# A change to a kernel

A Trainium2 kernel in Tile. Each change is traced through the code before it is run; then its result is given, and at the end why.

## The inputs

From the reference program:

~~~python
D_MODEL = 1024
BATCH = 1
SEQ = 2048
DEPTH = 1
HEAD_DIM = 64
N_Q_HEADS = 8
N_KV_HEADS = 2
GQ = N_Q_HEADS // N_KV_HEADS
WINDOW = 128
BLOCK = 128
ROPE_THETA = 10000.0
D_A = N_Q_HEADS * HEAD_DIM
D_KV = N_KV_HEADS * HEAD_DIM
CHUNK = 128
N_GROUPS = 4
D_B = D_MODEL // 2
GROUP_W = D_B // N_GROUPS
EPS = 1e-6
NEG = -1e30
SPLIT_SIZES = [D_A, D_KV, D_KV, D_A,
               D_B, D_B, D_B,
               2 * D_MODEL]
SPLIT_IDX = [int(s) for s in np.cumsum(SPLIT_SIZES)[:-1]]
D_IN = int(sum(SPLIT_SIZES))
kernel_name = "hybrid_swa_sink_gmlp_gated_block"
_drawn_inputs = setup_inputs
def setup_inputs(seed: int = 0) -> dict:
    key = jax.random.key(seed)
    ks = jax.random.split(key, 18)
    f32 = jnp.float32
    nrm = lambda k, shape, s: jax.random.normal(k, shape, f32) * s
    x = jax.random.normal(ks[0], (BATCH, SEQ, D_MODEL), f32)
    c = jax.random.normal(ks[1], (BATCH, D_MODEL), f32)
    positions = jnp.broadcast_to(jnp.arange(SEQ, dtype=jnp.int32), (BATCH, SEQ))
    return {
        "x": x,
        "c": c,
        "positions": positions,
        "w_ada": nrm(ks[2], (DEPTH, D_MODEL, 3 * D_MODEL), 0.5 * D_MODEL ** -0.5),
        "b_ada": nrm(ks[3], (DEPTH, 3 * D_MODEL), 0.02),
        "g_pre": 1.0 + nrm(ks[4], (DEPTH, D_MODEL), 0.05),
        "g_post": 1.0 + nrm(ks[5], (DEPTH, D_MODEL), 0.05),
        "w_in": nrm(ks[6], (DEPTH, D_MODEL, D_IN), D_MODEL ** -0.5),
        "sinks": nrm(ks[7], (DEPTH, N_Q_HEADS), 1.0),
        "ln_v_g": 1.0 + nrm(ks[8], (DEPTH, D_B), 0.05),
        "ln_v_b": nrm(ks[9], (DEPTH, D_B), 0.02),
        "w_s": nrm(ks[10], (DEPTH, N_GROUPS, CHUNK, CHUNK), CHUNK ** -0.5),
        "b_s": 1.0 + nrm(ks[11], (DEPTH, N_GROUPS, CHUNK), 0.1),
        "w_proj_a": nrm(ks[12], (DEPTH, D_A, D_MODEL), D_A ** -0.5),
        "w_proj_b": nrm(ks[13], (DEPTH, D_B, D_MODEL), D_B ** -0.5),
        "w_out": nrm(ks[14], (DEPTH, D_MODEL, D_MODEL), D_MODEL ** -0.5),
    }
def setup_inputs(seed=0):
    import zlib
    import numpy as np
    out = dict(_drawn_inputs(seed))
    spreads = {}
    factors = {'g_post': 3.502, 'sinks': 37.504, 'ln_v_g': 8.0, 'ln_v_b': 35.317, 'b_s': 2.746}
    for name, (base, spread) in spreads.items():
        noise = np.random.default_rng([zlib.crc32(name.encode()), seed]).standard_normal(out[name].shape)
        drawn = base * np.exp(spread * noise) if base else spread * noise
        out[name] = __import__('jax').numpy.asarray(drawn.astype(out[name].dtype))
    for name, factor in factors.items():
        out[name] = (out[name] * factor).astype(out[name].dtype)
    return out
~~~

## The kernel

This version passes the check below.

~~~python
import math
from contextlib import ExitStack
import concourse.bass as bass
import concourse.tile as tile
from concourse import mybir
from concourse._compat import with_exitstack
F32 = mybir.dt.float32
F32R = mybir.dt.float32r
I32 = mybir.dt.int32
AF = mybir.ActivationFunctionType
ALU = mybir.AluOpType
AX = mybir.AxisListType
P = 128
D = 1024
KT = D // P
SEQ = 2048
TG = 512
NG = SEQ // TG
TT = TG // P
NEG = -1e30
EPS = 1e-6
SM = 0.125
MAGIC = 12582912.0
C_C, C_BSH, C_BSC, C_GPRE, C_LNG, C_LNB, C_INV, C_SGN = 0, 8, 16, 24, 32, 36, 40, 41
NCOL = 42
def _pieces(v, bits):
    hi = round(v * 2.0**bits) / 2.0**bits
    return hi, v - hi
TWO_PI = 2.0 * math.pi
D1 = math.remainder(2.0**22, TWO_PI)
D0 = math.remainder(2.0**12, TWO_PI)
D1A, D1B = _pieces(D1, 11)
D0A, D0B = _pieces(D0, 11)
P1, P2 = _pieces(TWO_PI, 11)
@with_exitstack
def hybrid_block(ctx: ExitStack, tc: tile.TileContext, xt, x, wss, wgate, wB, wA, wF, wP, wO,
                 colc, rowc, bs, sinks, ws, pos, consts, mcp, out):
    nc = tc.nc
    act, dve, pool, pe = nc.scalar, nc.vector, nc.gpsimd, nc.tensor
    cp = ctx.enter_context(tc.tile_pool(name="cp", bufs=1))
    wp = ctx.enter_context(tc.tile_pool(name="wp", bufs=3))
    hp = ctx.enter_context(tc.tile_pool(name="hp", bufs=16))
    sp = ctx.enter_context(tc.tile_pool(name="sp", bufs=8))
    tp = ctx.enter_context(tc.tile_pool(name="tp", bufs=4))
    xp = ctx.enter_context(tc.tile_pool(name="xp", bufs=2))
    mp = ctx.enter_context(tc.tile_pool(name="mp", bufs=4))
    ps = ctx.enter_context(tc.tile_pool(name="ps", bufs=6, space=bass.MemoryType.PSUM))
    pS = ctx.enter_context(tc.tile_pool(name="pS", bufs=1, space=bass.MemoryType.PSUM))
    uid = [0]
    def nm(s):
        uid[0] += 1
        return f"{s}_{uid[0]}"
    def const(shape, name, dt=F32):
        return cp.tile(shape, dt, tag=name, name=name)
    def big(tag, dt=F32):
        pl = hp if tag == "h" else (tp if tag in ("u", "z", "t") else sp)
        return pl.tile([P, TG], dt, tag=tag, name=nm(tag))
    def small(n, tag):
        return mp.tile([P, n], F32, tag=tag, name=nm(tag))
    def bank():
        return ps.tile([P, 512], F32, tag="g", name=nm("g"))
    col = const([P, NCOL], "col")
    nc.sync.dma_start(col, colc)
    x_t = {}
    def load_x(g, tt):
        t = xp.tile([P, D], F32, tag="x", name=nm("x"))
        nc.sync.dma_start(t, x[g * TT + tt])
        return t
    cst = const([P, 3 * P], "cst")
    nc.scalar.dma_start(cst, consts)
    ident, mC, mP = cst[:, 0:P], cst[:, P : 2 * P], cst[:, 2 * P : 3 * P]
    mcpt = const([P, P], "mcpt", I32)
    nc.scalar.dma_start(mcpt, mcp)
    snk = const([P, 16], "snk")
    nc.scalar.dma_start(snk, sinks.broadcast_to([P, 16]))
    ones = const([P, P], "ones")
    dve.memset(ones, 1.0)
    nhalf = const([P, 4], "nhalf")
    dve.memset(nhalf, -0.5)
    neg = const([P, 1], "neg")
    pool.memset(neg, NEG)
    snk8 = const([P, 16], "snk8")
    dve.tensor_scalar(out=snk8, in0=snk, scalar1=1.0 / SM, scalar2=None, op0=ALU.mult)
    def pow_rstd(dst, src, scale):
        n = src.shape[1]
        v = small(n, "pw")
        pool.tensor_scalar(out=v, in0=src, scalar1=scale, scalar2=EPS, op0=ALU.mult, op1=ALU.add)
        pool.tensor_tensor(out=dst, in0=v, in1=nhalf[:, :n], op=ALU.pow)
    blocks = []
    for g in range(NG):
        blocks += [(wB[kt], 768) for kt in range(KT)]
        for hf in range(2):
            blocks += [(wA[hf][:, a * 320 : b * 320], (b - a) * 320) for a, b in ((0, 3), (3, 6), (6, 8))]
        n = 0
        for _ in range(11):
            blocks.append((wF[n], D))
            n += 1
        for j in range(KT):
            blocks += [(wF[n], D), (wF[n + 1], D), (wP[j], D)]
            n += 2
        blocks += [(wO[hf, kp], D) for hf in range(2) for kp in range(4)]
    raws, convs = {}, {}
    st = {"fetch": 0, "conv": 0, "get": 0}
    def w_fetch():
        i = st["fetch"]
        if i >= len(blocks):
            return
        src, n = blocks[i]
        r = wp.tile([P, D], F32, tag="wr", name=nm("wr"))
        nc.sync.dma_start(r[:, :n], src)
        raws[i] = r
        st["fetch"] += 1
    def w_conv():
        i = st["conv"]
        if i >= len(blocks):
            return
        n = blocks[i][1]
        r = raws.pop(i)
        hi = wp.tile([P, D], F32R, tag="wh", name=nm("wh"))
        lo = wp.tile([P, D], F32R, tag="wl", name=nm("wl"))
        act.copy(hi[:, :n], r[:, :n])
        dve.tensor_tensor(out=lo[:, :n], in0=r[:, :n], in1=hi[:, :n].bitcast(F32), op=ALU.subtract)
        convs[i] = (hi, lo)
        st["conv"] += 1
    def w_get():
        i = st["get"]
        while st["fetch"] < min(len(blocks), i + 5):
            if st["fetch"] >= st["conv"] + 3:
                w_conv()
            w_fetch()
        while st["conv"] < min(len(blocks), i + 3):
            w_conv()
        st["get"] += 1
        return convs.pop(i)
    def mm3(o, a, b, first, last):
        pe.matmul(o, a[0], b[0], start=first, stop=False)
        pe.matmul(o, a[0], b[1], start=False, stop=False)
        pe.matmul(o, a[1], b[0], start=False, stop=last)
    def split(src, dst_h, dst_l):
        act.copy(dst_h, src)
        dve.tensor_tensor(out=dst_l, in0=src, in1=dst_h.bitcast(F32), op=ALU.subtract)
    A = const([P, KT], "A")
    SH = const([P, KT], "SH")
    def h_stats(g):
        ss = small(TT, "ss")
        for tt in range(TT):
            xt_ = load_x(g, tt)
            act.activation(out=xt_, in_=xt_, func=AF.Square, accum_out=ss[:, tt : tt + 1])
        rs = small(TT, "rs")
        pow_rstd(rs, ss, 1.0 / D)
        rb = bank()
        for tt in range(TT):
            pe.matmul(rb[:, tt * P : (tt + 1) * P], rs[:, tt : tt + 1].broadcast_to([P, P]), ident,
                      start=True, stop=True)
        rbs = big("t")
        act.copy(rbs, rb)
        return rbs
    def h_load(g, kt):
        t = big("z")
        nc.sync.dma_start(t, xt[g, kt])
        return t
    def h_tile(kt, xk, rbs):
        dve.scalar_tensor_tensor(out=xk, in0=xk, scalar=A[:, kt : kt + 1], in1=rbs, op0=ALU.mult, op1=ALU.mult)
        hi = big("h", F32R)
        lo = big("h", F32R)
        act.activation(out=hi, in_=xk, func=AF.Identity, bias=SH[:, kt : kt + 1], scale=1.0)
        dve.scalar_tensor_tensor(out=lo, in0=xk, scalar=SH[:, kt : kt + 1], in1=hi.bitcast(F32),
                                 op0=ALU.add, op1=ALU.subtract)
        return hi, lo
    th = small(KT, "cth")
    cact = const([P, KT], "cact")
    act.activation(out=th, in_=col[:, C_C : C_C + KT], func=AF.Tanh, scale=0.5)
    dve.scalar_tensor_tensor(out=cact, in0=th, scalar=1.0, in1=col[:, C_C : C_C + KT], op0=ALU.add, op1=ALU.mult)
    dve.tensor_scalar(out=cact, in0=cact, scalar1=0.5, scalar2=None, op0=ALU.mult)
    rbs0 = h_stats(0)
    h_cur = []
    adatags = ("ya", "yb", "mA", "mB")
    for kt in range(KT):
        xk = h_load(0, kt)
        acc = tp.tile([P, 2 * P], F32, tag="acc", name=nm("acc"), bufs=2)
        for q in range(4):
            w = big(adatags[(kt * 4 + q) % 4])
            nc.sync.dma_start(w, wss[kt][:, q * 512 : (q + 1) * 512])
            for e in range(2):
                kk = 2 * q + e
                src = w[:, e * 256 : (e + 1) * 256]
                sc = cact[:, kk : kk + 1]
                if kk == 0:
                    dve.tensor_scalar(out=acc, in0=src, scalar1=sc, scalar2=None, op0=ALU.mult)
                else:
                    dve.scalar_tensor_tensor(out=acc, in0=src, scalar=sc, in1=acc, op0=ALU.mult, op1=ALU.add)
        pa = pS.tile([P, 2, 512], F32, tag="s", name=nm("s"))
        pe.matmul(pa[:, 0, 0:2], acc[:, 0:P], ones[:, 0:2], start=True, stop=True)
        pe.matmul(pa[:, 0, 2:4], acc[:, P : 2 * P], ones[:, 0:2], start=True, stop=True)
        dve.tensor_scalar(out=SH[:, kt : kt + 1], in0=pa[:, 0, 0:1], scalar1=col[:, C_BSH + kt : C_BSH + kt + 1],
                          scalar2=None, op0=ALU.add)
        dve.tensor_scalar(out=A[:, kt : kt + 1], in0=pa[:, 0, 2:3], scalar1=col[:, C_BSC + kt : C_BSC + kt + 1],
                          scalar2=1.0, op0=ALU.add, op1=ALU.add)
        dve.tensor_tensor(out=A[:, kt : kt + 1], in0=A[:, kt : kt + 1], in1=col[:, C_GPRE + kt : C_GPRE + kt + 1],
                          op=ALU.mult)
        h_cur.append(h_tile(kt, xk, rbs0))
        if kt < 2:
            w_fetch()
    kst = [[const([P, 5 * P], f"k{kv}{s}", F32R) for s in range(2)] for kv in range(2)]
    V = const([P, 5, P], "V")
    dve.memset(V[:, 0, :], 0.0)
    zz = tp.tile([P, P], F32, tag="acc", name=nm("acc"), bufs=2)
    pool.memset(zz, 0.0)
    for kv in range(2):
        for s in range(2):
            act.copy(kst[kv][s][:, 0:P], zz)
    vn = const([P, TT, 512], "vn")
    wT = const([P, 4, P], "wT")
    Tt = const([P, 4, P], "Tt")
    gg = const([P, D], "gg")
    cosT = const([P, TG], "cosT")
    sinT = const([P, TG], "sinT")
    Ct = const([P, TG], "Ct")
    St = const([P, TG], "St")
    def setup_rope():
        pi_ = sp.tile([P, TG], I32, tag="ya", name=nm("ya"))
        for g in range(NG):
            nc.gpsimd.dma_start(pi_[32 * g : 32 * (g + 1), :], pos[g : g + 1, :].broadcast_to([32, TG]))
        a, n1, r, n0, s = big("ya"), big("ya"), big("ya"), big("ya"), big("ya")
        def tsc(o, i, s1, op0, s2=None, op1=None):
            if op1 is None:
                dve.tensor_scalar(out=o, in0=i, scalar1=s1, scalar2=None, op0=op0)
            else:
                dve.tensor_scalar(out=o, in0=i, scalar1=s1, scalar2=s2, op0=op0, op1=op1)
        def stt(o, i, sc, i1):
            dve.scalar_tensor_tensor(out=o, in0=i, scalar=sc, in1=i1, op0=ALU.mult, op1=ALU.add)
        dve.tensor_copy(a, pi_)
        tsc(a, a, col[:, C_INV : C_INV + 1], ALU.mult)
        tsc(n1, a, 2.0**-22, ALU.mult, MAGIC, ALU.add)
        tsc(n1, n1, -MAGIC, ALU.add)
        stt(r, n1, -(2.0**22), a)
        tsc(n0, r, 2.0**-12, ALU.mult, MAGIC, ALU.add)
        tsc(n0, n0, -MAGIC, ALU.add)
        stt(r, n0, -(2.0**12), r)
        tsc(a, r, MAGIC * 2.0**-11, ALU.add)
        tsc(a, a, -MAGIC * 2.0**-11, ALU.add)
        dve.tensor_tensor(out=r, in0=r, in1=a, op=ALU.subtract)
        stt(s, n1, D1A, a)
        stt(s, n0, D0A, s)
        stt(r, n1, D1B, r)
        stt(r, n0, D0B, r)
        dve.tensor_tensor(out=a, in0=s, in1=r, op=ALU.add)
        tsc(a, a, 1.0 / TWO_PI, ALU.mult, MAGIC, ALU.add)
        tsc(a, a, -MAGIC, ALU.add)
        stt(s, a, -P1, s)
        stt(r, a, -P2, r)
        dve.tensor_tensor(out=r, in0=s, in1=r, op=ALU.add)
        tsc(r, r, 3.1415925, ALU.min, -3.1415925, ALU.max)
        act.activation(out=sinT, in_=r, func=AF.Sin)
        tsc(a, r, -1.0, ALU.mult)
        dve.tensor_tensor(out=a, in0=a, in1=r, op=ALU.max)
        tsc(a, a, -1.0, ALU.mult, math.pi / 2, ALU.add)
        act.activation(out=cosT, in_=a, func=AF.Sin)
    def load_rope(g):
        for r in range(4):
            nc.gpsimd.dma_start(Ct[32 * r : 32 * (r + 1), :], cosT[32 * g : 32 * (g + 1), :])
            nc.gpsimd.dma_start(St[32 * r : 32 * (r + 1), :], sinT[32 * g : 32 * (g + 1), :])
    def setup_sgu():
        nc.gpsimd.dma_start(wT, ws)
        pool.affine_select(out=wT, in_=wT, pattern=[[0, 4], [1, P]], compare_op=ALU.is_ge, fill=0.0,
                           base=0, channel_multiplier=-1)
        rw = bank()
        pe.matmul(rw, ones, wT.rearrange("p g t -> p (g t)"), start=True, stop=True)
        nc.gpsimd.dma_start(Tt.rearrange("p g t -> p (g t)"), bs.broadcast_to([P, 512]))
        for g in range(4):
            dve.scalar_tensor_tensor(out=Tt[:, g, :], in0=rw[:, g * P : (g + 1) * P],
                                     scalar=col[:, C_LNB + g : C_LNB + g + 1], in1=Tt[:, g, :],
                                     op0=ALU.mult, op1=ALU.add)
    def setup_gate():
        for i in range(16):
            kk, hf = i // 2, i % 2
            w = big("mB")
            nc.sync.dma_start(w, wgate[kk][:, hf * 512 : (hf + 1) * 512])
            o = gg[:, hf * 512 : (hf + 1) * 512]
            if kk == 0:
                dve.tensor_scalar(out=o, in0=w, scalar1=cact[:, 0:1], scalar2=None, op0=ALU.mult)
            else:
                dve.scalar_tensor_tensor(out=o, in0=w, scalar=cact[:, kk : kk + 1], in1=o, op0=ALU.mult, op1=ALU.add)
        bg = xp.tile([P, D], F32, tag="x", name=nm("x"))
        gp = xp.tile([P, D], F32, tag="x", name=nm("x"))
        nc.gpsimd.dma_start(bg, rowc[0:1, :].broadcast_to([P, D]))
        nc.gpsimd.dma_start(gp, rowc[1:2, :].broadcast_to([P, D]))
        for hf in range(2):
            o = gg[:, hf * 512 : (hf + 1) * 512]
            b = bank()
            pe.matmul(b, ones, o, start=True, stop=True)
            dve.tensor_tensor(out=o, in0=b, in1=bg[:, hf * 512 : (hf + 1) * 512], op=ALU.add)
            dve.tensor_tensor(out=o, in0=o, in1=gp[:, hf * 512 : (hf + 1) * 512], op=ALU.mult)
    def feat_unit(h, mid=None):
        hi, lo = w_get()
        b = bank()
        for kt in range(KT):
            sl = slice(kt * P, (kt + 1) * P)
            mm3(b, (hi[:, sl], lo[:, sl]), h[kt], kt == 0, kt == KT - 1)
            if mid is not None and kt == KT // 2 - 1:
                mid()
        return b
    def silu2(b, dst):
        t = big("t")
        act.activation(out=t, in_=b, func=AF.Tanh, scale=0.5)
        dve.scalar_tensor_tensor(out=dst, in0=t, scalar=1.0, in1=b, op0=ALU.add, op1=ALU.mult)
    def rope(raw, rot):
        dve.tensor_tensor(out=raw, in0=raw, in1=Ct, op=ALU.mult)
        dve.scalar_tensor_tensor(out=rot, in0=rot, scalar=col[:, C_SGN : C_SGN + 1], in1=St, op0=ALU.mult, op1=ALU.mult)
        dve.tensor_tensor(out=raw, in0=raw, in1=rot, op=ALU.add)
    def rotate(raw):
        rot = big("yb")
        for r in range(4):
            s = r ^ 1
            nc.gpsimd.dma_start(rot[32 * r : 32 * (r + 1), :], raw[32 * s : 32 * (s + 1), :])
        return rot
    def group(g, h):
        load_rope(g)
        if g > 0:
            for kv in range(2):
                for s in range(2):
                    act.copy(kst[kv][s][:, 0:P], kst[kv][s][:, 4 * P : 5 * P].bitcast(F32))
            act.copy(V[:, 0, :], V[:, 4, :])
        accs = [bank() for _ in range(6)]
        for kt in range(KT):
            hi, lo = w_get()
            for i in range(6):
                sl = slice(i * P, (i + 1) * P)
                mm3(accs[i], (hi[:, sl], lo[:, sl]), h[kt], kt == 0, kt == KT - 1)
        raws_ = []
        for i in range(5):
            r = big("ya")
            if i % 2 == 0:
                act.copy(r, accs[i])
            else:
                dve.tensor_copy(r, accs[i])
            raws_.append((r, rotate(r)))
        u = [big("u")]
        act.activation(out=u[0], in_=accs[5], func=AF.Gelu)
        va = []
        for hf in range(2):
            acc = [bank() for _ in range(TT)]
            va.append(acc)
            kt = 0
            for n in (3, 3, 2):
                hi, lo = w_get()
                for i in range(n):
                    sl = slice(i * 320, (i + 1) * 320)
                    for tt in range(TT):
                        ts_ = slice(tt * P, (tt + 1) * P)
                        mm3(acc[tt][:, 0:320], (h[kt][0][:, ts_], h[kt][1][:, ts_]), (hi[:, sl], lo[:, sl]),
                            kt == 0, kt == KT - 1)
                    kt += 1
                if hf == 0 and kt == 3:
                    qst = []
                    for i, (r, rot) in enumerate(raws_):
                        rope(r, rot)
                        if i == 0:
                            ks = slice(P, 5 * P)
                            for kv in range(2):
                                src = r[64 * kv : 64 * (kv + 1), :]
                                own = slice(64 * kv, 64 * (kv + 1))
                                oth = slice(64 * (1 - kv), 64 * (2 - kv))
                                act.copy(kst[kv][0][own, ks], src)
                                act.copy(kst[kv][0][oth, ks], src)
                                hs = kst[kv][0][own, ks].bitcast(F32)
                                dve.tensor_tensor(out=kst[kv][1][own, ks], in0=src, in1=hs, op=ALU.subtract)
                                dve.tensor_tensor(out=kst[kv][1][oth, ks], in0=src, in1=hs, op=ALU.subtract)
                        else:
                            pair = []
                            for kv in range(2):
                                q = big("mA", F32R)
                                src = r[64 * kv : 64 * (kv + 1), :]
                                own = slice(64 * kv, 64 * (kv + 1))
                                oth = slice(64 * (1 - kv), 64 * (2 - kv))
                                act.copy(q[own, :], src)
                                dve.tensor_tensor(out=q[oth, :], in0=src, in1=q[own, :].bitcast(F32), op=ALU.subtract)
                                pair.append(q)
                            qst.append(pair)
            for tt in range(TT):
                if hf == 0:
                    act.activation(out=vn[:, tt, 0:320], in_=acc[tt][:, 0:320], func=AF.Gelu)
                else:
                    act.activation(out=vn[:, tt, 320:512], in_=acc[tt][:, 0:192], func=AF.Gelu)
                    dve.tensor_copy(V[:, tt + 1, :], acc[tt][:, 192:320])
        mv = small(2 * TT, "mv")
        for tt in range(TT):
            bst = small(6, "bst")
            dve.bn_stats(out=bst, in_=vn[:, tt, :])
            dve.bn_aggr(out=mv[:, 2 * tt : 2 * tt + 2], in_=bst)
        rv = small(TT, "rv")
        pow_rstd(rv, mv.rearrange("p (t two) -> p t two", two=2)[:, :, 1], 1.0)
        for tt in range(TT):
            dve.tensor_scalar(out=vn[:, tt, :], in0=vn[:, tt, :], scalar1=mv[:, 2 * tt : 2 * tt + 1],
                              scalar2=rv[:, tt : tt + 1], op0=ALU.subtract, op1=ALU.mult)
        for i in range(3):
            b = feat_unit(h)
            t = big("u")
            act.activation(out=t, in_=b, func=AF.Gelu)
            u.append(t)
        units = [(q, pr) for q in range(4) for pr in range(2)]
        ya = [(big("ya", F32R), big("ya", F32R)) for _ in range(4)]
        za = []
        state = {}
        def att_scores(n):
            q, pr = units[n]
            S = pS.tile([P, 2, 512], F32, tag="s", name=nm("s"))
            for b2 in range(2):
                blk = 2 * pr + b2
                for kv in range(2):
                    o = S[:, b2, kv * 256 : (kv + 1) * 256]
                    lq = qst[q][kv][:, blk * P : (blk + 1) * P]
                    pe.matmul(o, lq, kst[kv][0][:, blk * P : (blk + 2) * P], start=True, stop=False)
                    pe.matmul(o, lq, kst[kv][1][:, blk * P : (blk + 2) * P], start=False, stop=True)
            S4 = S.rearrange("p b (k j) -> p (b k) j", k=2)
            if g == 0 and pr == 0:
                dve.copy_predicated(S4[:, 0:2, P : 2 * P], mcpt[:, None, :].broadcast_to([P, 2, P]),
                                    neg.unsqueeze(2).broadcast_to([P, 2, P]))
                dve.copy_predicated(S4[:, 2:4, P : 2 * P], mcpt[:, None, :].broadcast_to([P, 2, P]), S4[:, 2:4, 0:P])
            else:
                dve.copy_predicated(S4[:, :, P : 2 * P], mcpt[:, None, :].broadcast_to([P, 4, P]), S4[:, :, 0:P])
            mx = small(4, "mx")
            dve.tensor_reduce(out=mx, in_=S4[:, :, P : 2 * P], axis=AX.X, op=ALU.max)
            dve.tensor_tensor(out=mx, in0=mx, in1=snk8[:, q * 4 : (q + 1) * 4], op=ALU.max)
            nb = small(4, "nb")
            dve.tensor_scalar(out=nb, in0=mx, scalar1=-SM, scalar2=None, op0=ALU.mult)
            es = small(4, "es")
            dve.tensor_tensor(out=es, in0=snk[:, q * 4 : (q + 1) * 4], in1=nb, op=ALU.add)
            Pt = big("mB")
            sm = small(4, "sm")
            for m in range(4):
                act.activation(out=Pt[:, m * P : (m + 1) * P], in_=S4[:, m, P : 2 * P], func=AF.Exp, scale=SM,
                               bias=nb[:, m : m + 1], accum_out=sm[:, m : m + 1])
            act.activation(out=es, in_=es, func=AF.Exp)
            dve.tensor_tensor(out=sm, in0=sm, in1=es, op=ALU.add)
            rc = small(4, "rc")
            dve.reciprocal(out=rc, in_=sm)
            P4 = Pt.rearrange("p (m j) -> p m j", m=4)
            dve.tensor_tensor(out=P4, in0=P4, in1=rc.unsqueeze(2).broadcast_to([P, 4, P]), op=ALU.mult)
            state[n] = Pt
        def att_trans(n):
            Pt = state[n]
            b = bank()
            for m in range(4):
                pe.transpose(b[:, m * P : (m + 1) * P], Pt[:, m * P : (m + 1) * P], ident)
            b4 = b.rearrange("p (m j) -> p m j", m=4)
            pc, pp = big("mB"), big("mB")
            dve.tensor_tensor(out=pc.rearrange("p (m j) -> p m j", m=4), in0=b4,
                              in1=mC[:, None, :].broadcast_to([P, 4, P]), op=ALU.mult)
            dve.tensor_tensor(out=pp.rearrange("p (m j) -> p m j", m=4), in0=b4,
                              in1=mP[:, None, :].broadcast_to([P, 4, P]), op=ALU.mult)
            state[n] = (pc, pp)
        def att_pv(n):
            q, pr = units[n]
            pc, pp = state.pop(n)
            b = bank()
            for b2 in range(2):
                blk = 2 * pr + b2
                for k, src in ((1, pc), (0, pp)):
                    for kv in range(2):
                        m = b2 * 2 + kv
                        pe.matmul(b[64 * kv : 64 * (kv + 1), b2 * P : (b2 + 1) * P],
                                  V[:, blk + k, 64 * kv : 64 * (kv + 1)], src[:, m * P : (m + 1) * P],
                                  start=(k == 1), stop=(k == 0))
            sl = slice(pr * 256, (pr + 1) * 256)
            t = big("t")
            dve.tensor_tensor(out=t[:, 0:256], in0=b[:, 0:256], in1=za[q][:, sl], op=ALU.mult)
            act.activation(out=ya[q][0][:, sl], in_=t[:, 0:256], func=AF.Copy, scale=0.5)
            dve.scalar_tensor_tensor(out=ya[q][1][:, sl], in0=t[:, 0:256], scalar=0.5,
                                     in1=ya[q][0][:, sl].bitcast(F32), op0=ALU.mult, op1=ALU.subtract)
        yb = []
        def sv_unit(c):
            b = bank()
            for ch in range(TT):
                pe.matmul(b[:, ch * P : (ch + 1) * P], vn[:, ch, c * P : (c + 1) * P], wT[:, c, :],
                          start=True, stop=True)
            t = big("t")
            dve.scalar_tensor_tensor(out=t.rearrange("p (c t) -> p c t", c=TT),
                                     in0=b.rearrange("p (c t) -> p c t", c=TT),
                                     scalar=col[:, C_LNG + c : C_LNG + c + 1],
                                     in1=Tt[:, c, None, :].broadcast_to([P, TT, P]), op0=ALU.mult, op1=ALU.add)
            dve.tensor_tensor(out=t, in0=t, in1=u[c], op=ALU.mult)
            hi, lo = big("yb", F32R), big("yb", F32R)
            act.activation(out=hi, in_=t, func=AF.Copy, scale=0.5)
            dve.scalar_tensor_tensor(out=lo, in0=t, scalar=0.5, in1=hi.bitcast(F32), op0=ALU.mult, op1=ALU.subtract)
            yb.append((hi, lo))
        plan = ["a", "a", "b", "a", "b", "a", "b", "b"]
        att_scores(0)
        nb_ = 0
        for n in range(8):
            mid = (lambda k=n - 1: att_pv(k)) if n > 0 else None
            b = feat_unit(h, mid)
            if plan[n] == "a":
                t = big("z")
                silu2(b, t)
                za.append(t)
            else:
                t = big("t")
                silu2(b, t)
                dve.tensor_tensor(out=u[nb_], in0=u[nb_], in1=t, op=ALU.mult)
                nb_ += 1
            att_trans(n)
            if n + 1 < 8:
                att_scores(n + 1)
            if plan[n] == "b":
                sv_unit(nb_ - 1)
        merged = []
        for j in range(KT):
            mid = (lambda: att_pv(7)) if j == 0 else None
            ba = feat_unit(h, mid)
            ta = big("t")
            act.activation(out=ta, in_=ba, func=AF.Tanh, scale=0.5)
            bb = feat_unit(h)
            tb = big("t")
            act.activation(out=tb, in_=bb, func=AF.Tanh, scale=0.5)
            hi, lo = w_get()
            prs = []
            for s, y in ((0, ya), (1, yb)):
                b = bank()
                for kt in range(4):
                    sl = slice((s * 4 + kt) * P, (s * 4 + kt + 1) * P)
                    mm3(b, (hi[:, sl], lo[:, sl]), y[kt], kt == 0, kt == 3)
                prs.append(b)
            dve.scalar_tensor_tensor(out=ta, in0=ta, scalar=1.0, in1=prs[0], op0=ALU.add, op1=ALU.mult)
            dve.scalar_tensor_tensor(out=tb, in0=tb, scalar=1.0, in1=prs[1], op0=ALU.add, op1=ALU.mult)
            dve.tensor_tensor(out=ta, in0=ta, in1=tb, op=ALU.add)
            mh, ml = big("mA", F32R), big("mB", F32R)
            act.activation(out=mh, in_=ta, func=AF.Copy, scale=0.5)
            dve.scalar_tensor_tensor(out=ml, in0=ta, scalar=0.5, in1=mh.bitcast(F32), op0=ALU.mult, op1=ALU.subtract)
            merged.append((mh, ml))
        h_next, rbs = [], None
        y0s, ss = [], small(2 * TT, "yss")
        for hf in range(2):
            acc = [bank() for _ in range(TT)] if hf == 0 else [bank(), bank()]
            if hf == 1:
                s = pS.tile([P, 2, 512], F32, tag="s", name=nm("s"))
                acc += [s[:, 0, :], s[:, 1, :]]
            for kp in range(4):
                hi, lo = w_get()
                for e in range(2):
                    kt = 2 * kp + e
                    sl = slice(e * 512, (e + 1) * 512)
                    for tt in range(TT):
                        ts_ = slice(tt * P, (tt + 1) * P)
                        mm3(acc[tt], (merged[kt][0][:, ts_], merged[kt][1][:, ts_]), (hi[:, sl], lo[:, sl]),
                            kt == 0, kt == KT - 1)
                if g + 1 < NG and hf == 0 and kp == 0:
                    rbs = h_stats(g + 1)
                if g + 1 < NG and (hf, kp) >= (0, 2) and len(h_next) < KT:
                    for _ in range(2):
                        kt = len(h_next)
                        h_next.append(h_tile(kt, h_load(g + 1, kt), rbs))
            for tt in range(TT):
                if hf == 0:
                    y0 = big("u")
                    act.copy(y0, acc[tt])
                    y0s.append(y0)
                    junk = big("t")
                    act.activation(out=junk, in_=y0, func=AF.Square, accum_out=ss[:, tt : tt + 1])
                else:
                    junk = big("t")
                    act.activation(out=junk, in_=acc[tt], func=AF.Square,
                                   accum_out=ss[:, TT + tt : TT + tt + 1])
        st_ = small(TT, "yst")
        dve.tensor_tensor(out=st_, in0=ss[:, 0:TT], in1=ss[:, TT : 2 * TT], op=ALU.add)
        ry = small(TT, "ry")
        pow_rstd(ry, st_, 1.0 / D)
        for tt in range(TT):
            xr = load_x(g, tt)
            for hf in range(2):
                src = y0s[tt] if hf == 0 else acc[tt]
                t = big("t")
                sl = slice(hf * 512, (hf + 1) * 512)
                dve.scalar_tensor_tensor(out=t, in0=src, scalar=ry[:, tt : tt + 1], in1=gg[:, sl],
                                         op0=ALU.mult, op1=ALU.mult)
                dve.tensor_tensor(out=xr[:, sl], in0=xr[:, sl], in1=t, op=ALU.add)
            nc.scalar.dma_start(out[(g * TT + tt) * P : (g * TT + tt + 1) * P, :], xr)
        return h_next
    setup_rope()
    setup_sgu()
    setup_gate()
    for g in range(NG):
        h_cur = group(g, h_cur)
def _layout(inputs):
    import numpy as np
    a = {k: np.asarray(v) for k, v in inputs.items()}
    f = np.ascontiguousarray
    x = a["x"][0]
    r = {}
    r["xt"] = f(x.reshape(NG, TG, KT, P).transpose(0, 2, 3, 1))
    r["x"] = f(x.reshape(SEQ // P, P, D))
    wada = a["w_ada"][0].reshape(KT, P, 3, KT, P)
    r["wss"] = f(wada[:, :, :2].transpose(3, 1, 0, 2, 4)).reshape(KT, P, 2048)
    r["wgate"] = f(wada[:, :, 2]).reshape(KT, P, D)
    w = a["w_in"][0]
    o = np.cumsum([0, 512, 128, 128, 512, 512, 512, 512, 2048])
    wq, wk, wv, wza, wu, wvb, wzb, wg = (w[:, o[i] : o[i + 1]] for i in range(8))
    heads = np.arange(512).reshape(2, 4, 64).transpose(1, 0, 2).reshape(-1)
    wq, wza = wq[:, heads], wza[:, heads]
    def tiles(m):
        return m.reshape(KT, P, -1, P).transpose(2, 1, 0, 3).reshape(-1, P, KT * P)
    r["wB"] = f(np.concatenate([wk, wq, wu[:, :P]], axis=1).reshape(KT, P, 768))
    wa = np.concatenate([wvb, wv], axis=1).reshape(KT, P, 2, 320)
    r["wA"] = f(wa.transpose(2, 1, 0, 3)).reshape(2, P, KT * 320)
    tu, tza, tzb, tg = tiles(wu), tiles(wza), tiles(wzb), tiles(wg)
    seq = [tu[1], tu[2], tu[3], tza[0], tza[1], tzb[0], tza[2], tzb[1], tza[3], tzb[2], tzb[3]]
    for j in range(KT):
        seq += [tg[j], tg[KT + j]]
    r["wF"] = f(np.stack(seq))
    pa = a["w_proj_a"][0][heads].reshape(4, P, KT, P)
    pb = a["w_proj_b"][0].reshape(4, P, KT, P)
    r["wP"] = f(np.concatenate([pa, pb]).transpose(2, 1, 0, 3)).reshape(KT, P, D)
    r["wO"] = f(a["w_out"][0].reshape(4, 2, P, 2, 512).transpose(3, 0, 2, 1, 4)).reshape(2, 4, P, D)
    col = np.zeros((P, NCOL), np.float32)
    ba = a["b_ada"][0].reshape(3, KT, P)
    col[:, C_C : C_C + 8] = a["c"][0].reshape(KT, P).T
    col[:, C_BSH : C_BSH + 8] = ba[0].T
    col[:, C_BSC : C_BSC + 8] = ba[1].T
    col[:, C_GPRE : C_GPRE + 8] = a["g_pre"][0].reshape(KT, P).T
    col[:, C_LNG : C_LNG + 4] = a["ln_v_g"][0].reshape(4, P).T
    col[:, C_LNB : C_LNB + 4] = a["ln_v_b"][0].reshape(4, P).T
    inv = np.float32(10000.0) ** (-np.arange(32, dtype=np.float32) / np.float32(32))
    col[:, C_INV] = np.tile(inv, 4)
    col[:, C_SGN] = np.tile(np.repeat(np.float32([-1.0, 1.0]), 32), 2)
    r["colc"] = col
    r["rowc"] = f(np.stack([a["b_ada"][0][2048:], a["g_post"][0]]))
    r["bs"] = f(a["b_s"][0].reshape(1, 512))
    sk = a["sinks"][0].reshape(2, 4).T
    r["sinks"] = f(np.stack([sk, sk], axis=1).reshape(1, 16))
    r["ws"] = f(a["w_s"][0].transpose(2, 0, 1))
    r["pos"] = f(a["positions"].reshape(NG, TG))
    i = np.arange(P)
    le = (i[:, None] <= i[None, :]).astype(np.float32)
    r["consts"] = f(np.concatenate([np.eye(P, dtype=np.float32), le, 1.0 - le], axis=1))
    r["mcp"] = (i[None, :] > i[:, None]).astype(np.int32)
    return r
_ORDER = ["xt", "x", "wss", "wgate", "wB", "wA", "wF", "wP", "wO", "colc", "rowc", "bs", "sinks", "ws", "pos",
          "consts", "mcp"]
def kernel(**inputs):
    import numpy as _np
    import concourse.bacc as _bacc
    import concourse.tile as _tile
    from concourse import mybir as _mybir
    from concourse.bass_utils import run_bass_kernel_spmd as _run
    data = _layout(inputs)
    nc = _bacc.Bacc("TRN2", target_bir_lowering=False, num_devices=1)
    arrays, args = {}, []
    for name in _ORDER:
        a = data[name]
        arrays[f"in_{name}"] = a
        args.append(nc.dram_tensor(f"in_{name}", a.shape, _mybir.dt.from_np(a.dtype), kind="ExternalInput").ap())
    args.append(nc.dram_tensor("out_0", (SEQ, D), _mybir.dt.float32, kind="ExternalOutput").ap())
    with _tile.TileContext(nc) as tc:
        hybrid_block(tc, *args)
    r = _run(nc, [arrays], core_ids=[0])
    return r.results[0]["out_0"].reshape(1, SEQ, D)
~~~

## The check

Each version is built for the chip and then run in the instruction-level simulator with its race detector on. The run must end, and the outputs must be finite and agree with the reference within bounds. A version can fail by a data race, a semaphore race, a deadlock, NaN or inf, wrong values, a read of memory that it has not written, or a refusal by the build. The simulator fills memory that was never written with NaN and refuses most reads of bytes that still belong to an earlier tile. Tile gives a tile its slot at its first write; tiles of one tag take their slots in the order in which the code first writes them, while other ready work may be reordered; a deadlock over slots is found when the kernel is built.

## Change 1, to the kernel above

~~~diff
--- before.py
+++ after.py
@@ -86,19 +86,24 @@
         v = small(n, "pw")
         pool.tensor_scalar(out=v, in0=src, scalar1=scale, scalar2=EPS, op0=ALU.mult, op1=ALU.add)
         pool.tensor_tensor(out=dst, in0=v, in1=nhalf[:, :n], op=ALU.pow)
-    blocks = []
+    NB = 7
+    blocks, kept = [], []
     for g in range(NG):
-        blocks += [(wB[kt], 768) for kt in range(KT)]
+        if g == 0:
+            blocks += [(wB[kt], NB * P) for kt in range(KT)]
+        else:
+            blocks += [(wF[n], D) for n in range(NB)]
         for hf in range(2):
             blocks += [(wA[hf][:, a * 320 : b * 320], (b - a) * 320) for a, b in ((0, 3), (3, 6), (6, 8))]
-        n = 0
-        for _ in range(11):
+        n = NB
+        for _ in range(10):
             blocks.append((wF[n], D))
             n += 1
         for j in range(KT):
             blocks += [(wF[n], D), (wF[n + 1], D), (wP[j], D)]
             n += 2
-        blocks += [(wO[hf, kp], D) for hf in range(2) for kp in range(4)]
+        blocks += [(wO[hf, kp], D) for hf, kp in ((0, 0), (0, 1), (1, 0), (0, 2), (1, 1), (0, 3), (1, 2), (1, 3))]
+        kept += [len(blocks) - 6, len(blocks) - 4, len(blocks) - 2, len(blocks) - 1]
     raws, convs = {}, {}
     st = {"fetch": 0, "conv": 0, "get": 0}
     def w_fetch():
@@ -116,20 +121,29 @@
             return
         n = blocks[i][1]
         r = raws.pop(i)
+        st["conv"] += 1
+        if i in kept:
+            pairs = []
+            for e in range(2):
+                hi, lo = big("ya", F32R), big("yb", F32R)
+                split(r[:, e * 512 : (e + 1) * 512], hi, lo)
+                pairs.append((hi, lo))
+            convs[i] = pairs
+            return
         hi = wp.tile([P, D], F32R, tag="wh", name=nm("wh"))
         lo = wp.tile([P, D], F32R, tag="wl", name=nm("wl"))
         act.copy(hi[:, :n], r[:, :n])
         dve.tensor_tensor(out=lo[:, :n], in0=r[:, :n], in1=hi[:, :n].bitcast(F32), op=ALU.subtract)
         convs[i] = (hi, lo)
-        st["conv"] += 1
+    def w_ahead():
+        while st["fetch"] < min(len(blocks), st["conv"] + 3):
+            w_fetch()
     def w_get():
         i = st["get"]
-        while st["fetch"] < min(len(blocks), i + 5):
-            if st["fetch"] >= st["conv"] + 3:
-                w_conv()
-            w_fetch()
+        w_ahead()
         while st["conv"] < min(len(blocks), i + 3):
             w_conv()
+            w_ahead()
         st["get"] += 1
         return convs.pop(i)
     def mm3(o, a, b, first, last):
@@ -146,15 +160,16 @@
         for tt in range(TT):
             xt_ = load_x(g, tt)
             act.activation(out=xt_, in_=xt_, func=AF.Square, accum_out=ss[:, tt : tt + 1])
+        rbs = big("t")
+        bcast_rstd(ss, bank(), rbs)
+        return rbs
+    def bcast_rstd(ss, rb, rbs):
         rs = small(TT, "rs")
         pow_rstd(rs, ss, 1.0 / D)
-        rb = bank()
         for tt in range(TT):
             pe.matmul(rb[:, tt * P : (tt + 1) * P], rs[:, tt : tt + 1].broadcast_to([P, P]), ident,
                       start=True, stop=True)
-        rbs = big("t")
         act.copy(rbs, rb)
-        return rbs
     def h_load(g, kt):
         t = big("z")
         nc.sync.dma_start(t, xt[g, kt])
@@ -172,12 +187,29 @@
     act.activation(out=th, in_=col[:, C_C : C_C + KT], func=AF.Tanh, scale=0.5)
     dve.scalar_tensor_tensor(out=cact, in0=th, scalar=1.0, in1=col[:, C_C : C_C + KT], op0=ALU.add, op1=ALU.mult)
     dve.tensor_scalar(out=cact, in0=cact, scalar1=0.5, scalar2=None, op0=ALU.mult)
-    rbs0 = h_stats(0)
-    h_cur = []
+    xk0 = []
+    for kt in range(KT):
+        xk = tp.tile([P, TG], F32, tag="zu"[kt % 2], name=nm("x0"))
+        nc.sync.dma_start(xk, xt[0, kt])
+        xk0.append(xk)
+    sq = xp.tile([P, D], F32, tag="x", name="sq")[:, 0:TG]
+    for kt in range(KT):
+        if kt == 0:
+            act.activation(out=sq, in_=xk0[kt], func=AF.Square)
+        else:
+            t = big("t")
+            act.activation(out=t, in_=xk0[kt], func=AF.Square)
+            dve.tensor_tensor(out=sq, in0=sq, in1=t, op=ALU.add)
+    s0 = pS.tile([P, 2, 512], F32, tag="s", name="s0")
+    for tt in range(TT):
+        pe.matmul(s0[:, 1, 2 * tt : 2 * tt + 2], sq[:, tt * P : (tt + 1) * P], ones[:, 0:2], start=True, stop=True)
+    ss0 = small(TT, "ss")
+    dve.tensor_copy(ss0, s0[:, 1, 0 : 2 * TT].rearrange("p (t two) -> p t two", two=2)[:, :, 0])
+    rbs0 = big("t")
+    bcast_rstd(ss0, s0[:, 0, :], rbs0)
     adatags = ("ya", "yb", "mA", "mB")
-    for kt in range(KT):
-        xk = h_load(0, kt)
-        acc = tp.tile([P, 2 * P], F32, tag="acc", name=nm("acc"), bufs=2)
+    def ada(kt):
+        accs = [tp.tile([P, 2 * P], F32, tag=f"acc{i}", name=nm("acc"), bufs=1) for i in range(2)]
         for q in range(4):
             w = big(adatags[(kt * 4 + q) % 4])
             nc.sync.dma_start(w, wss[kt][:, q * 512 : (q + 1) * 512])
@@ -185,26 +217,28 @@
                 kk = 2 * q + e
                 src = w[:, e * 256 : (e + 1) * 256]
                 sc = cact[:, kk : kk + 1]
-                if kk == 0:
+                acc = accs[e]
+                if kk < 2:
                     dve.tensor_scalar(out=acc, in0=src, scalar1=sc, scalar2=None, op0=ALU.mult)
                 else:
                     dve.scalar_tensor_tensor(out=acc, in0=src, scalar=sc, in1=acc, op0=ALU.mult, op1=ALU.add)
-        pa = pS.tile([P, 2, 512], F32, tag="s", name=nm("s"))
-        pe.matmul(pa[:, 0, 0:2], acc[:, 0:P], ones[:, 0:2], start=True, stop=True)
-        pe.matmul(pa[:, 0, 2:4], acc[:, P : 2 * P], ones[:, 0:2], start=True, stop=True)
-        dve.tensor_scalar(out=SH[:, kt : kt + 1], in0=pa[:, 0, 0:1], scalar1=col[:, C_BSH + kt : C_BSH + kt + 1],
+        return accs
+    def ada_fin(kt, accs):
+        o = s0[:, 1, 16 + 4 * kt : 20 + 4 * kt]
+        for i in range(2):
+            for e in range(2):
+                pe.matmul(o[:, 2 * i : 2 * i + 2], accs[e][:, i * P : (i + 1) * P], ones[:, 0:2],
+                          start=e == 0, stop=e == 1)
+        dve.tensor_scalar(out=SH[:, kt : kt + 1], in0=o[:, 0:1], scalar1=col[:, C_BSH + kt : C_BSH + kt + 1],
                           scalar2=None, op0=ALU.add)
-        dve.tensor_scalar(out=A[:, kt : kt + 1], in0=pa[:, 0, 2:3], scalar1=col[:, C_BSC + kt : C_BSC + kt + 1],
+        dve.tensor_scalar(out=A[:, kt : kt + 1], in0=o[:, 2:3], scalar1=col[:, C_BSC + kt : C_BSC + kt + 1],
                           scalar2=1.0, op0=ALU.add, op1=ALU.add)
         dve.tensor_tensor(out=A[:, kt : kt + 1], in0=A[:, kt : kt + 1], in1=col[:, C_GPRE + kt : C_GPRE + kt + 1],
                           op=ALU.mult)
-        h_cur.append(h_tile(kt, xk, rbs0))
-        if kt < 2:
-            w_fetch()
     kst = [[const([P, 5 * P], f"k{kv}{s}", F32R) for s in range(2)] for kv in range(2)]
     V = const([P, 5, P], "V")
     dve.memset(V[:, 0, :], 0.0)
-    zz = tp.tile([P, P], F32, tag="acc", name=nm("acc"), bufs=2)
+    zz = big("t")[:, 0:P]
     pool.memset(zz, 0.0)
     for kv in range(2):
         for s in range(2):
@@ -315,28 +349,49 @@
             nc.gpsimd.dma_start(rot[32 * r : 32 * (r + 1), :], raw[32 * s : 32 * (s + 1), :])
         return rot
     def group(g, h):
-        load_rope(g)
         if g > 0:
+            load_rope(g)
             for kv in range(2):
                 for s in range(2):
                     act.copy(kst[kv][s][:, 0:P], kst[kv][s][:, 4 * P : 5 * P].bitcast(F32))
             act.copy(V[:, 0, :], V[:, 4, :])
-        accs = [bank() for _ in range(6)]
-        for kt in range(KT):
-            hi, lo = w_get()
-            for i in range(6):
-                sl = slice(i * P, (i + 1) * P)
-                mm3(accs[i], (hi[:, sl], lo[:, sl]), h[kt], kt == 0, kt == KT - 1)
-        raws_ = []
-        for i in range(5):
-            r = big("ya")
-            if i % 2 == 0:
-                act.copy(r, accs[i])
+        raws_, u = [], []
+        def evict(i, b):
+            if i < 5:
+                r = big("ya")
+                if i % 2 == 0:
+                    act.copy(r, b)
+                else:
+                    dve.tensor_copy(r, b)
+                raws_.append((r, rotate(r)))
             else:
-                dve.tensor_copy(r, accs[i])
-            raws_.append((r, rotate(r)))
-        u = [big("u")]
-        act.activation(out=u[0], in_=accs[5], func=AF.Gelu)
+                t = big("u")
+                act.activation(out=t, in_=b, func=AF.Gelu)
+                u.append(t)
+        if g == 0:
+            accs = [bank() for _ in range(6)] + [s0[:, 0, :]]
+            nxt = ada(0)
+            ada_fin(0, nxt)
+            h.append(h_tile(0, xk0[0], rbs0))
+            for kt in range(KT):
+                hi, lo = w_get()
+                if kt + 1 < KT:
+                    nxt = ada(kt + 1)
+                for i in range(NB):
+                    sl = slice(i * P, (i + 1) * P)
+                    mm3(accs[i], (hi[:, sl], lo[:, sl]), h[kt], kt == 0, kt == KT - 1)
+                    if i == 2 and kt + 1 < KT:
+                        ada_fin(kt + 1, nxt)
+                        h.append(h_tile(kt + 1, xk0[kt + 1], rbs0))
+            for i in range(NB):
+                evict(i, accs[i])
+            setup_rope()
+            load_rope(0)
+            setup_sgu()
+            setup_gate()
+        else:
+            for i in range(NB):
+                evict(i, feat_unit(h))
         va = []
         for hf in range(2):
             acc = [bank() for _ in range(TT)]
@@ -393,7 +448,7 @@
         for tt in range(TT):
             dve.tensor_scalar(out=vn[:, tt, :], in0=vn[:, tt, :], scalar1=mv[:, 2 * tt : 2 * tt + 1],
                               scalar2=rv[:, tt : tt + 1], op0=ALU.subtract, op1=ALU.mult)
-        for i in range(3):
+        for i in range(2):
             b = feat_unit(h)
             t = big("u")
             act.activation(out=t, in_=b, func=AF.Gelu)
@@ -530,55 +585,52 @@
             merged.append((mh, ml))
         h_next, rbs = [], None
         y0s, ss = [], small(2 * TT, "yss")
-        for hf in range(2):
-            acc = [bank() for _ in range(TT)] if hf == 0 else [bank(), bank()]
-            if hf == 1:
-                s = pS.tile([P, 2, 512], F32, tag="s", name=nm("s"))
-                acc += [s[:, 0, :], s[:, 1, :]]
-            for kp in range(4):
-                hi, lo = w_get()
-                for e in range(2):
-                    kt = 2 * kp + e
-                    sl = slice(e * 512, (e + 1) * 512)
-                    for tt in range(TT):
-                        ts_ = slice(tt * P, (tt + 1) * P)
-                        mm3(acc[tt], (merged[kt][0][:, ts_], merged[kt][1][:, ts_]), (hi[:, sl], lo[:, sl]),
-                            kt == 0, kt == KT - 1)
-                if g + 1 < NG and hf == 0 and kp == 0:
-                    rbs = h_stats(g + 1)
-                if g + 1 < NG and (hf, kp) >= (0, 2) and len(h_next) < KT:
-                    for _ in range(2):
-                        kt = len(h_next)
-                        h_next.append(h_tile(kt, h_load(g + 1, kt), rbs))
-            for tt in range(TT):
-                if hf == 0:
-                    y0 = big("u")
-                    act.copy(y0, acc[tt])
-                    y0s.append(y0)
-                    junk = big("t")
-                    act.activation(out=junk, in_=y0, func=AF.Square, accum_out=ss[:, tt : tt + 1])
-                else:
-                    junk = big("t")
-                    act.activation(out=junk, in_=acc[tt], func=AF.Square,
-                                   accum_out=ss[:, TT + tt : TT + tt + 1])
-        st_ = small(TT, "yst")
-        dve.tensor_tensor(out=st_, in0=ss[:, 0:TT], in1=ss[:, TT : 2 * TT], op=ALU.add)
-        ry = small(TT, "ry")
-        pow_rstd(ry, st_, 1.0 / D)
+        acc = [bank() for _ in range(TT)]
+        wo = []
+        for kp in range(4):
+            hi, lo = w_get()
+            for e in range(2):
+                kt = 2 * kp + e
+                sl = slice(e * 512, (e + 1) * 512)
+                for tt in range(TT):
+                    ts_ = slice(tt * P, (tt + 1) * P)
+                    mm3(acc[tt], (merged[kt][0][:, ts_], merged[kt][1][:, ts_]), (hi[:, sl], lo[:, sl]),
+                        kt == 0, kt == KT - 1)
+            if kp == 0 and g + 1 < NG:
+                rbs = h_stats(g + 1)
+            if kp > 0:
+                wo += w_get()
+        wo += w_get()
+        for tt in range(TT):
+            y0 = big("u")
+            act.copy(y0, acc[tt])
+            y0s.append(y0)
+            junk = big("t")
+            act.activation(out=junk, in_=y0, func=AF.Square, accum_out=ss[:, tt : tt + 1])
         for tt in range(TT):
             xr = load_x(g, tt)
+            b = bank()
+            ts_ = slice(tt * P, (tt + 1) * P)
+            for kt in range(KT):
+                mm3(b, (merged[kt][0][:, ts_], merged[kt][1][:, ts_]), wo[kt], kt == 0, kt == KT - 1)
+            if g + 1 < NG:
+                for _ in range(2):
+                    kt = len(h_next)
+                    h_next.append(h_tile(kt, h_load(g + 1, kt), rbs))
+            junk = big("t")
+            act.activation(out=junk, in_=b, func=AF.Square, accum_out=ss[:, TT + tt : TT + tt + 1])
+            ry = small(1, "ry")
+            dve.tensor_tensor(out=ry, in0=ss[:, tt : tt + 1], in1=ss[:, TT + tt : TT + tt + 1], op=ALU.add)
+            pow_rstd(ry, ry, 1.0 / D)
             for hf in range(2):
-                src = y0s[tt] if hf == 0 else acc[tt]
+                src = y0s[tt] if hf == 0 else b
                 t = big("t")
                 sl = slice(hf * 512, (hf + 1) * 512)
-                dve.scalar_tensor_tensor(out=t, in0=src, scalar=ry[:, tt : tt + 1], in1=gg[:, sl],
-                                         op0=ALU.mult, op1=ALU.mult)
+                dve.scalar_tensor_tensor(out=t, in0=src, scalar=ry, in1=gg[:, sl], op0=ALU.mult, op1=ALU.mult)
                 dve.tensor_tensor(out=xr[:, sl], in0=xr[:, sl], in1=t, op=ALU.add)
-            nc.scalar.dma_start(out[(g * TT + tt) * P : (g * TT + tt + 1) * P, :], xr)
+            nc.sync.dma_start(out[(g * TT + tt) * P : (g * TT + tt + 1) * P, :], xr)
         return h_next
-    setup_rope()
-    setup_sgu()
-    setup_gate()
+    h_cur = []
     for g in range(NG):
         h_cur = group(g, h_cur)
 def _layout(inputs):
@@ -599,11 +651,12 @@
     wq, wza = wq[:, heads], wza[:, heads]
     def tiles(m):
         return m.reshape(KT, P, -1, P).transpose(2, 1, 0, 3).reshape(-1, P, KT * P)
-    r["wB"] = f(np.concatenate([wk, wq, wu[:, :P]], axis=1).reshape(KT, P, 768))
+    r["wB"] = f(np.concatenate([wk, wq, wu[:, : 2 * P]], axis=1).reshape(KT, P, 896))
     wa = np.concatenate([wvb, wv], axis=1).reshape(KT, P, 2, 320)
     r["wA"] = f(wa.transpose(2, 1, 0, 3)).reshape(2, P, KT * 320)
     tu, tza, tzb, tg = tiles(wu), tiles(wza), tiles(wzb), tiles(wg)
-    seq = [tu[1], tu[2], tu[3], tza[0], tza[1], tzb[0], tza[2], tzb[1], tza[3], tzb[2], tzb[3]]
+    tk, tq = tiles(wk), tiles(wq)
+    seq = [tk[0], tq[0], tq[1], tq[2], tq[3], tu[0], tu[1], tu[2], tu[3], tza[0], tza[1], tzb[0], tza[2], tzb[1], tza[3], tzb[2], tzb[3]]
     for j in range(KT):
         seq += [tg[j], tg[KT + j]]
     r["wF"] = f(np.stack(seq))
~~~

### Trace

1. The hunks, in order.
 - `blocks`: group 0 keeps fused `wB` blocks (7 columns of P). Groups 1 to 3 use `wF[0..6]`, `wO` is reordered, and `kept` is added.
 - `w_conv`: kept blocks go to four tiles of `ya`/`yb`. `w_ahead` replaces the fetch loop.
 - `h_stats`/`bcast_rstd`: split in two, using a `t` tile and one bank.
 - Prologue: `xk0` in tags `z`/`u`, `sq` in `x`, `s0` in `pS`, `rbs0` in `t`.
 - `ada`/`ada_fin`: tags `acc0`, `acc1`; columns 16 to 47 of `s0[:, 1]`.
 - `zz` moves to `t`.
 - `group`: `evict`, seven accumulators, and `setup_rope`, `load_rope(0)`, `setup_sgu`, `setup_gate` after the evictions of group 0.
 - `range(3)` becomes `range(2)`.
 - Output projection: the second half is run per `tt` from `wo`; the store moves to `nc.sync`.
 - `_layout`: `wB` 896 wide, `seq` longer.

2. Block indices. With `base` as the first `wO` block, the order is (0,0),(0,1),(1,0),(0,2),(1,1),(0,3),(1,2),(1,3). `kept` names lengths minus 6, 4, 2, 1, which are base+2, +4, +6, +7: the four hf=1 blocks. Gets run as follows: kp=0 takes (0,0); kp=1 takes (0,1) then (1,0); kp=2 takes (0,2),(1,1); kp=3 takes (0,3),(1,2); the last takes (1,3). `wo` grows by two pairs each time, in kt order 0..7. These agree.

3. Feature order. `seq` has 17 leading tiles plus 16 gates, 33 in all. The builder takes n=0..6, then 10 from 7 to 16, then pairs 17..32. Consumers in groups 1 to 3 take seven units by `evict(i, feat_unit(h))`, two in `range(2)` and eight in the plan: 17. In group 0 the seven come from `wB`, whose columns are k, q0..q3, u0, u1: 128+512+256 = 896 = `NB * P`. The `wr` tile is 1024 wide, so it fits.

4. Weight rings. Can `wr` exceed 3? `w_ahead` fetches while fetch < conv+3, so at most three raw tiles are unconverted. `wh`/`wl`: at get i, conversions reach i+2, and i-1 has had its matmuls traced. Three slots suffice. `split` is defined after `w_conv` but before any call of it.

5. Kept tiles. Four blocks times two give 8 `ya` and 8 `yb` tiles, exactly `bufs=8`. The first conversion, of base+2, is traced at get base+0, after the `prs` matmuls of j=7 have read the old `ya`/`yb` pairs. They are freed by the `wo[kt]` matmuls before the next group's `evict` writes `ya`. No cycle arises there.

6. Prologue. `xk0` takes four `z` and four `u` slots, each freed by its `h_tile`. `sq` holds squares summed over kt; the matmul with `ones[:, 0:2]` sums the partitions, and column 0 of each pair goes to `ss0`. Total per token is over 1024 features, matching the scale 1/D. `rbs0` holds one of four `t` slots until `h_tile(7)`; `zz` and other temporaries use the rest.

7. PSUM `s0`. Bank 0 first takes the rstd broadcast, is copied to `rbs0`, then becomes `accs[6]`. Bank 1 holds columns 0..7, then 16+4kt..19+4kt, up to 47. Does each new start damage another group? A `first_mm` clears bits, not data, over the bank, as the Trainium skill's PSUM page says. In `ada_fin` the e=0 and e=1 matmuls of one `i` are adjacent, and the earlier groups in the bank are complete. The long accumulation is in the other bank. This is closed by `start=e == 0, stop=e == 1`. Banks: 6 in `ps` plus 2 in `pS` are 8.

8. `ada` accumulators: `acc = accs[e]`, set at `kk < 2`, added for kk 2..7. `ada(1)` is traced after `ada_fin(0)`, and `ada(kt+1)` after `ada_fin(kt)`, so the one slot of each accumulator tag is freed by earlier matmuls. Its four weight tiles use one slot of each of `ya`,`yb`,`mA`,`mB`, freed by their two reads.

9. The moved `setup_rope`. Who holds `ya` when it runs? `for i in range(NB): evict(i, accs[i])` comes first; for i=0..4 it executes `r = big("ya")`, writes it, and stores `(r, rotate(r))` in `raws_`. These five tiles are read again by `rope(r, rot)` and the copies into `kst` and `q`, in the va loop at `hf == 0 and kt == 3`, which is traced later. So five of the eight `ya` slots are held.

10. First writes of `ya` inside `setup_rope`, by count.
 - `pi_`: the DMA writes slot 6.
 - `a`: `dve.tensor_copy(a, pi_)` takes slot 7, and `pi_` is then free.
 - `n1`: `tsc(n1, a, ...)` makes 5+2 = 7 live.
 - `r`: `stt(r, n1, -(2.0**22), a)` makes 8 live.
 - `n0`: `tsc(n0, r, ...)` needs a ninth.
 Could `a` or `n1` be free by then? `a` is rewritten by `tsc(a, r, MAGIC * 2.0**-11, ALU.add)`, `n1` is read by `stt(s, n1, D1A, a)`, and `r` is the input. None is free. `s` would need a tenth.

11. Can a raw tile be released first? Its last readers follow `rope`, whose first instruction reads `Ct`. `Ct` is written by `load_rope(0)` from `cosT`, and `cosT` by the last activation of `setup_rope`, which depends on `n0`. So `n0` waits for a raw slot, the raw tile waits for `rope`, and `rope` waits for `n0`. Reordering ready work cannot help: ya tiles are first written in code order, the five raws first. In the previous version `setup_rope` ran before `group`, with no raw tile live. The cycle is closed.

12. Remaining places. `yb` holds five rotated tiles and setup adds none; `setup_gate` uses `mB`, and its `bg`, `gp` use two `x` slots free after `sq`. `rw` and `b` use evicted banks. In the tail, `acc` takes 4 banks while `h_stats` takes a fifth; `y0s` uses four `u` slots, `h_next` takes `h` slots freed after the last `feat_unit`. `pow_rstd(ry, ry, 1.0 / D)` passes through `v`, SBUF only, so it is legal for the Pool engine. The accumulator tags total 2 KiB as before, so space hardly changes.

13. Weighing. The arithmetic and layouts agree, and no illegal operand was found. The slot cycle on `ya` in group 0 needs nine slots of eight on every schedule, and it is met when the kernel is built, before any simulated value. The forecast is a deadlock over slots.

Verdict before the run: it deadlocks (chance of passing: 3 in 100).

### Result

The version deadlocked.

~~~text
DeadlockException: Deadlock detected!
Tile x_599_3095 (needed by I-3096, InstDMACopy from kernel.py::67) is waiting for a slot of tag 'x' of pool 'xp' (bufs=2); all of that tag's slots are held by x_573_2985, x_586_3040.
Tile ya_141_708 (needed by I-715, InstTensorScalarPtr from kernel.py::263) is waiting for a slot of tag 'ya' of pool 'sp' (bufs=8); all of that tag's slots are held by ya_125_661, ya_127_668, ya_129_675, ya_131_682, ya_133_689, ya_138_705, ya_139_706, ya_140_707.
Tile wh_264_1391 (needed by I-1393, InstTensorCopy from kernel.py::135) is waiting for a slot of tag 'wh' of pool 'wp' (bufs=3); all of that tag's slots are held by wh_210_1163, wh_230_1233, wh_246_1305.
Tile wr_266_1395 (needed by I-1396, InstDMACopy from kernel.py::115) is waiting for a slot of tag 'wr' of pool 'wp' (bufs=3); all of that tag's slots are held by wr_212_1167, wr_232_1237, wr_248_1309.
If the tiles on a line above must be live at the same time, raise bufs= for their tag or give some of them another tag.
  line 706, in kernel: with _tile.TileContext(nc) as tc:
~~~

## Trying a fix

Steps 9 to 11 found it: ya_125 to ya_133 are the five raw tiles, ya_138 to ya_140 are a, n1 and r, and ya_141 is n0, the ninth claim on eight slots. Running setup_rope() before the evictions removes the overlap and keeps the fused start.

~~~diff
--- before.py
+++ after.py
@@ -384,7 +384,7 @@
                         ada_fin(kt + 1, nxt)
                         h.append(h_tile(kt + 1, xk0[kt + 1], rbs0))
+            setup_rope()
             for i in range(NB):
                 evict(i, accs[i])
-            setup_rope()
             load_rope(0)
             setup_sgu()
~~~

The setup now first-writes six ya tiles while no raw tile is live, and none of its inputs needs an eviction or a PSUM bank; the five raw tiles follow as slots free. setup_sgu() stays after the evictions, where banks are free. The x, wh and wr lines look like consequences of the ya wait. The remaining risk is a fault hidden in the new tail or the shared s0 banks, both recounted as sound. Chance of passing: 87 in 100.

The patched version passed the check.

The run confirms that the earlier `setup_rope()` removes the slot cycle, and the check found no second fault behind it; the patched version was not run on a chip. The patch cures the fault. It keeps the change; evictions of raw tiles can now wait for `ya` slots that the setup uses. By the code, giving the setup's tiles the tag `mA` should also serve, since its `ada` tiles are finished and its `q` tiles come later.

## Why change 1 failed

The rule, from the code and the message: tiles of one tag that are live together need that many slots, and a wait for a slot must not lead back to the tile that waits. Here the count would reach ten at `s`, against `bufs=8`.

Before the change, `setup_rope()` ran before `group`, so at most five tiles of the tag were live in it and no raw tile was among them.

On a chip. The build stops while the instructions are being ordered, so no program exists and nothing reaches a chip.

The trace in hindsight. The forecast before the run was right and reached by the real cause. Steps 9 to 11 decided it, and the message names the same holders and the same waiting tile.

The patched version settles that the other reworked parts, examined in steps 2 to 8 and 12, build and give right values in the simulator.

To carry over. When a setup routine is moved to a point where tiles of the tag it borrows are already live, count its peak of live tiles on top of those held. If the sum exceeds the slots, check whether the holders' last readers wait, directly or through other waits, for anything that the routine has yet to write.
